# Placement of the PLE weight tiles in the weight stream, first-square accumulation on the Scalar engine, and a reordered first projection turn on the Vector engine

A Trainium2 kernel in raw Bass, reviewed for correctness before it was run.

## The reference

~~~python
import math
import jax, jax.numpy as jnp
from jax import lax
import numpy as np
D_MODEL = 1024
BATCH = 1
SEQ = 512
DEPTH = 2
N_MIXERS = 2
N_HEADS = 16
HEAD_DIM = D_MODEL // N_HEADS
ATTN_WIDTH = N_HEADS * HEAD_DIM
Q_BLOCK = 128
CONV_WIDTH = D_MODEL
CONV_TAPS = 3
PLE_DIM = 256
N_ATTN_LAYERS = (DEPTH + 1) // 2
N_CONV_LAYERS = DEPTH // 2
ATTN_IN_COLS = 4 * ATTN_WIDTH + N_HEADS
CONV_IN_COLS = 4 * CONV_WIDTH
RMS_EPS = 1e-6
kernel_name = "fox_shortconv_interleaved_hybrid"
def rmsnorm(x, g):
    xf = x.astype(jnp.float32)
    y = xf * lax.rsqrt(jnp.mean(xf * xf, axis=-1, keepdims=True) + RMS_EPS)
    return (y * g.astype(jnp.float32)).astype(x.dtype)
def fox_attention(q, k, v, log_f):
    b, s, h, dh = q.shape
    nb = s // Q_BLOCK
    scale = 1.0 / math.sqrt(dh)
    c = jnp.cumsum(log_f, axis=1)
    c_keys = jnp.transpose(c, (0, 2, 1))
    q_blocks = jnp.transpose(q.reshape(b, nb, Q_BLOCK, h, dh), (1, 0, 2, 3, 4))
    c_blocks = jnp.transpose(c.reshape(b, nb, Q_BLOCK, h), (1, 0, 3, 2))
    starts = jnp.arange(nb, dtype=jnp.int32) * Q_BLOCK
    k_pos = jnp.arange(s, dtype=jnp.int32)
    def one_block(args):
        qi, ci, start = args
        logits = jnp.einsum('bqhd,bkhd->bhqk', qi, k).astype(jnp.float32) * scale
        logits = logits + ci[..., :, None] - c_keys[:, :, None, :]
        q_pos = start + jnp.arange(Q_BLOCK, dtype=jnp.int32)
        causal = k_pos[None, :] <= q_pos[:, None]
        logits = jnp.where(causal[None, None], logits, -jnp.inf)
        probs = jax.nn.softmax(logits, axis=-1)
        return jnp.einsum('bhqk,bkhd->bqhd', probs.astype(v.dtype), v)
    out = lax.map(one_block, (q_blocks, c_blocks, starts))
    return jnp.transpose(out, (1, 0, 2, 3, 4)).reshape(b, s, h, dh)
def fox_mixer(h, w_in, b_f, w_out):
    b, s, _ = h.shape
    proj = h @ w_in
    q = proj[..., 0 * ATTN_WIDTH:1 * ATTN_WIDTH].reshape(b, s, N_HEADS, HEAD_DIM)
    k = proj[..., 1 * ATTN_WIDTH:2 * ATTN_WIDTH].reshape(b, s, N_HEADS, HEAD_DIM)
    v = proj[..., 2 * ATTN_WIDTH:3 * ATTN_WIDTH].reshape(b, s, N_HEADS, HEAD_DIM)
    z = proj[..., 3 * ATTN_WIDTH:4 * ATTN_WIDTH]
    f_logit = proj[..., 4 * ATTN_WIDTH:].astype(jnp.float32) + b_f.astype(jnp.float32)
    log_f = jax.nn.log_sigmoid(f_logit)
    o = fox_attention(q, k, v, log_f).reshape(b, s, ATTN_WIDTH)
    return (o * jax.nn.silu(z)) @ w_out
def causal_depthwise_conv(u, w):
    s = u.shape[1]
    u_pad = jnp.pad(u, ((0, 0), (CONV_TAPS - 1, 0), (0, 0)))
    y = u_pad[:, 0:s] * w[0]
    for tap in range(1, CONV_TAPS):
        y = y + u_pad[:, tap:tap + s] * w[tap]
    return y
def conv_mixer(h, w_in, conv_w, w_out):
    proj = h @ w_in
    gate_b = proj[..., 0 * CONV_WIDTH:1 * CONV_WIDTH]
    gate_c = proj[..., 1 * CONV_WIDTH:2 * CONV_WIDTH]
    h_in = proj[..., 2 * CONV_WIDTH:3 * CONV_WIDTH]
    z = proj[..., 3 * CONV_WIDTH:4 * CONV_WIDTH]
    y = gate_b * causal_depthwise_conv(gate_c * h_in, conv_w)
    return (y * jax.nn.silu(z)) @ w_out
def setup_inputs(seed: int = 0) -> dict:
    key = jax.random.key(seed)
    ks = jax.random.split(key, 16)
    f32 = jnp.float32
    d = D_MODEL
    x = jax.random.normal(ks[0], (BATCH, SEQ, d), f32)
    p = jax.random.normal(ks[1], (DEPTH, BATCH, SEQ, PLE_DIM), f32)
    attn_w_in = jax.random.normal(ks[2], (N_ATTN_LAYERS, d, ATTN_IN_COLS), f32) * d ** -0.5
    attn_b_f = jax.random.uniform(ks[3], (N_ATTN_LAYERS, N_HEADS), f32, 1.0, 4.0)
    attn_w_out = jax.random.normal(ks[4], (N_ATTN_LAYERS, ATTN_WIDTH, d), f32) * ATTN_WIDTH ** -0.5
    conv_w_in = jax.random.normal(ks[5], (N_CONV_LAYERS, d, CONV_IN_COLS), f32) * d ** -0.5
    conv_kernel = jax.random.normal(ks[6], (N_CONV_LAYERS, CONV_TAPS, CONV_WIDTH), f32) * CONV_TAPS ** -0.5
    conv_w_out = jax.random.normal(ks[7], (N_CONV_LAYERS, CONV_WIDTH, d), f32) * CONV_WIDTH ** -0.5
    norm_pre = 1.0 + 0.05 * jax.random.normal(ks[8], (DEPTH, d), f32)
    norm_post = 1.0 + 0.05 * jax.random.normal(ks[9], (DEPTH, d), f32)
    pe_norm = 1.0 + 0.05 * jax.random.normal(ks[10], (DEPTH, d), f32)
    pe_w_gate = jax.random.normal(ks[11], (DEPTH, d, d), f32) * d ** -0.5
    pe_w_proj = jax.random.normal(ks[12], (DEPTH, PLE_DIM, d), f32) * PLE_DIM ** -0.5
    return {"x": x, "p": p,
            "attn_w_in": attn_w_in, "attn_b_f": attn_b_f, "attn_w_out": attn_w_out,
            "conv_w_in": conv_w_in, "conv_kernel": conv_kernel, "conv_w_out": conv_w_out,
            "norm_pre": norm_pre, "norm_post": norm_post,
            "pe_norm": pe_norm, "pe_w_gate": pe_w_gate, "pe_w_proj": pe_w_proj}
def reference(x, p, attn_w_in, attn_b_f, attn_w_out, conv_w_in, conv_kernel, conv_w_out,
              norm_pre, norm_post, pe_norm, pe_w_gate, pe_w_proj):
    for i in range(DEPTH):
        h = rmsnorm(x, norm_pre[i])
        j = i // N_MIXERS
        if i % N_MIXERS == 0:
            y = fox_mixer(h, attn_w_in[j], attn_b_f[j], attn_w_out[j])
        else:
            y = conv_mixer(h, conv_w_in[j], conv_kernel[j], conv_w_out[j])
        x = x + rmsnorm(y, norm_post[i])
        gate = jax.nn.sigmoid(rmsnorm(x, pe_norm[i]) @ pe_w_gate[i])
        x = x + gate * (p[i] @ pe_w_proj[i])
    return x
_drawn_inputs = setup_inputs
def setup_inputs(seed=0):
    import zlib
    import numpy as np
    out = dict(_drawn_inputs(seed))
    spreads = {}
    factors = {'pe_norm': 5.23}
    for name, (base, spread) in spreads.items():
        noise = np.random.default_rng([zlib.crc32(name.encode()), seed]).standard_normal(out[name].shape)
        drawn = base * np.exp(spread * noise) if base else spread * noise
        out[name] = __import__('jax').numpy.asarray(drawn.astype(out[name].dtype))
    for name, factor in factors.items():
        out[name] = (out[name] * factor).astype(out[name].dtype)
    return out
~~~

## The kernel before

This version passed the check below.

Parts that the change does not touch are left out, as marked.

~~~python
from contextlib import ExitStack
import numpy as np
import concourse.bass as bass
from concourse import mybir
F32 = mybir.dt.float32
F32R = mybir.dt.float32r
ALU = mybir.AluOpType
ACT = mybir.ActivationFunctionType
P = 128
SEQ = 512
D = 1024
KT = D // P
TT = SEQ // P
HEADS = 16
DH = D // HEADS
PAIRS = HEADS // 2
PLE = 256
PLE_KT = PLE // P
TAPS = 3
EPS = 1e-6
MASKED = -1e30
RING = 4
RAW = 2
LOGIT_BUFS = 4
PT_STEP = (TT - 1) * P
PLE_STEPS = KT // 2
WIDE = 2
STEP_QKVZ = 0
TAIL_STEPS = 2 * (KT - 1) + PLE_STEPS
STEP_OUT = [STEP_QKVZ + 4 * PAIRS, STEP_QKVZ + 4 * PAIRS + TAIL_STEPS + 4 * KT]
STEP_PLE = [s + KT - 1 for s in STEP_OUT]
STEP_GATE = [s + PLE_STEPS for s in STEP_PLE]
STEP_CONV = STEP_OUT[0] + TAIL_STEPS
SLOT_QKVZ = 0
SLOT_OUT = [SLOT_QKVZ + 4 * PAIRS, SLOT_QKVZ + 4 * PAIRS + 6 * KT]
SLOT_GATE = [s + KT for s in SLOT_OUT]
SLOT_CONV = SLOT_GATE[0] + KT
SLOTS = SLOT_GATE[1] + KT
PLE_AFTER = 5
F_PART = 32
TR_BANKS = 3
POOL_TILES = [1, 4]
USE_V = 0
USE_T = -8
ACT_H = [0, 3 * KT]
ACT_U = [KT, 4 * KT]
ACT_G = [2 * KT, 5 * KT]
SCORE_AT = {0: 0, 1: 1, 2: 2, 3: 3, 6: 4, 7: 5, 8: 6, 9: 7}
TRANSPOSE_AT = {3: 0, 4: 1, 5: 2, 6: 3, 9: 4, 10: 5, 11: 6, 12: 7}
PV_AT = {8: 0, 13: 1}
SUM_AT = {9: 0, 14: 1}
WEIGHTS_AT = 2
V_AT = 14
GROUPS = 16
BEHIND = 3
def wait(eng, sem, count):
    if not isinstance(count, int) or count > 0:
        eng.wait_ge(sem, count)
def stream(slot):
    return slot + PLE_KT * sum(slot > s + PLE_AFTER for s in SLOT_OUT)
def tile_step(first, m):
    return first + m - (m > WIDE)
def trunk(nc, xT_in, pT_in, weights, f_in, b_f_in, pre_in, post_in, pe_in, taps_in, outT):
    negc_dram = nc.dram_tensor("negc_scratch", [HEADS, SEQ], F32).ap()
    ctx = ExitStack()
    with ctx:
        def sb(name, shape, dt=F32, at=ctx):
            return at.enter_context(nc.sbuf_tensor(name, shape, dt))
        def sem(name):
            return ctx.enter_context(nc.semaphore(name))
        xT = sb("xT", [P, KT, SEQ])
        act_hi = [sb(f"act{i}_hi", [P, KT, SEQ], F32R) for i in range(2)]
# ... lines 73 to 144 left out
        ps_pj = [ctx.enter_context(nc.psum_tensor(f"ps_pj{i}", [P, SEQ], F32)) for i in range(2)]
        ps_sc = [ctx.enter_context(nc.psum_tensor(f"ps_sc{i}", [P, SEQ], F32)) for i in range(2)]
        ps_tr = [ctx.enter_context(nc.psum_tensor(f"ps_tr{i}", [P, SEQ], F32)) for i in range(TR_BANKS)]
        ps_o = ctx.enter_context(nc.psum_tensor("ps_o", [P, SEQ], F32))
# ... lines 149 to 166 left out
        consts = sem("consts")
        mean_ready = sem("mean_ready")
        x_sq = sem("x_sq")
        x_acc = sem("x_acc")
        act_hi_done = sem("act_hi_done")
        act_ready = sem("act_ready")
        f_chain = sem("f_chain")
        f_act = sem("f_act")
        negc_stored = sem("negc_stored")
        bias_loaded = [sem(f"bias_loaded{h}") for h in range(2)]
        bias_ready = [sem(f"bias_ready{h}") for h in range(2)]
        q_hi_done = sem("q_hi_done")
        k_hi_done = sem("k_hi_done")
        qk_ready = sem("qk_ready")
        v_hi_done = sem("v_hi_done")
        z_tanh_done = sem("z_tanh_done")
        sc_done = sem("sc_done")
        logit_ready = sem("logit_ready")
        exp_done = sem("exp_done")
        rec_done = sem("rec_done")
        prob_ready = sem("prob_ready")
        pt_hi_done = sem("pt_hi_done")
        pv_done = sem("pv_done")
        o_half_done = sem("o_half_done")
        o_free = sem("o_free")
# ... lines 192 to 215 left out
        block = ctx.enter_context(nc.Block())
        def count(c, per, m0, jj):
            return c + per * m0 + 2 * per * jj
        def halved(c, per, m0, jj):
# ... lines 220 to 233 left out
        def _(sp):
            def load_slot(slot, place):
                wait(sp, w_ready, slot - RAW + 1)
                src = weights[bass.ds(slot, 1), :, :].rearrange("o p (k c) -> p (o k) c", c=P)
                sp.dma_start(w_raw[place % RAW][:], src).then_inc(w_loaded[place % RAW], 16)
            def load_bias(a, h):
                wait(sp, logit_ready, 8 * a - 8 + 4 * h + 4)
                for i in range(TT):
                    n = (i + 1) * P
# ... lines 243 to 287 left out
        def _(pool):
            nc.gpsimd.memset(ident[:], 0.0).then_inc(consts, 1)
            pool.wait_ge(consts, 1)
            nc.gpsimd.affine_select(out=ident[:], in_=ident[:], compare_op=ALU.not_equal, fill=1.0, base=0,
                                    pattern=[[-1, P]], channel_multiplier=1).then_inc(consts, 1)
            nc.gpsimd.memset(mean_f[:], 1.0 / D).then_inc(consts, 1)
            nc.gpsimd.memset(future[:], 0.0).then_inc(consts, 1)
            pool.wait_ge(consts, 4)
            nc.gpsimd.affine_select(out=future[:], in_=future[:], compare_op=ALU.is_ge, fill=MASKED, base=0,
                                    pattern=[[-1, P]], channel_multiplier=1).then_inc(consts, 1)
            pool.wait_ge(consts, 5)
            def weight_lo(slot, place):
                pool.wait_ge(w_hi_done, slot + stream(place) - place + 1)
                nc.gpsimd.tensor_tensor(w_lo[place % RING][:], w_raw[stream(place) % RAW][:], w_hi[place % RING][:],
                                        ALU.subtract).then_inc(w_ready, 1)
            def ple_weight_lo(l):
                for k in range(PLE_KT):
                    position = SLOT_OUT[l] + l * PLE_KT + PLE_AFTER + 1 + k
                    pool.wait_ge(w_hi_done, position + 1)
                    nc.gpsimd.tensor_tensor(w_ple_lo[:, k], w_raw[position % RAW][:].rearrange("p k c -> p (k c)"),
                                            w_ple_hi[:, k], ALU.subtract).then_inc(w_ready, 1)
            def mask(a, h):
                pool.wait_ge(bias_loaded[h], 64 * a + 64)
                for i in range(TT):
                    diagonal = bias[h][:, i, i * P:(i + 1) * P]
                    nc.gpsimd.tensor_tensor(diagonal, diagonal, future[:], ALU.add).then_inc(bias_ready[h], 1)
            def turn(m):
                weight_lo(3 + 4 * m, 3)
                weight_lo(4 + 4 * m, 4)
                mask(m, 0)
                weight_lo(5 + 4 * m, 5)
                weight_lo(6 + 4 * m, 6)
                mask(m, 1)
            pool.wait_ge(f_hi_done, 1)
            nc.gpsimd.tensor_tensor(f_w[:, :, F_PART:2 * F_PART], f_raw[:], f_w[:, :, 0:F_PART], ALU.subtract
                                    ).then_inc(f_ready, 1)
            for slot in range(3):
                weight_lo(slot, slot)
            with pool.Fori(0, PAIRS) as m:
                turn(m)
            def add_square(n):
                pool.wait_ge(sq_ready, n + 1)
                if n % KT == 0:
                    pool.wait_ge(acc_ready, n // KT + 1)
                    nc.gpsimd.tensor_copy(acc[:], sq[n % 2][:]).then_inc(acc_done, 1)
                else:
                    pool.wait_ge(acc_done, n)
                    nc.gpsimd.tensor_tensor(acc[:], acc[:], sq[n % 2][:], ALU.add).then_inc(acc_done, 1)
            for l in range(2):
                for m in range(KT):
                    weight_lo(SLOT_OUT[l] + m + 3, SLOT_OUT[l] + m + 3)
                    if m + 3 == PLE_AFTER:
                        ple_weight_lo(l)
                    add_square(3 * KT * l + m)
                pool.wait_ge(rs_ready, 3 * l + 2)
                for m in range(KT):
                    for i, tile in enumerate(POOL_TILES):
                        if m == 2 * i:
                            nc.gpsimd.tensor_tensor(t_b[i][:], yT[:, tile, :], rs[:], ALU.mult).then_inc(y_scaled, 1)
                    add_square(3 * KT * l + KT + m)
                    if m == 4:
                        weight_lo(SLOT_GATE[l] + 3, SLOT_GATE[l] + 3)
                for m in range(KT):
                    for slot in ([4, 5] if m == 0 else [m + 5]):
                        if slot < KT + 3 * (l == 0):
# ... lines 353 to 355 left out
                if l == 0:
                    with pool.Fori(0, KT) as m:
                        for j in range(4):
                            weight_lo(4 * m + SLOT_CONV + 3 + j, SLOT_CONV + 3 + j)
        @block.scalar
        def _(act):
            def weight_hi(slot, place):
                position = stream(place)
                act.wait_ge(w_loaded[position % RAW], 16 * (position // RAW + 1) + (16 // RAW) * (slot - place))
                if place >= RING:
                    act.wait_ge(pj_done, last_step(place - RING) + 1 + (slot - place))
                nc.scalar.copy(w_hi[place % RING][:], w_raw[position % RAW][:]).then_inc(w_hi_done, 1)
            def ple_weight_hi(l):
                for k in range(PLE_KT):
                    position = SLOT_OUT[l] + l * PLE_KT + PLE_AFTER + 1 + k
                    act.wait_ge(w_loaded[position % RAW], 16 * (position // RAW + 1))
                    nc.scalar.copy(w_ple_hi[:, k], w_raw[position % RAW][:].rearrange("p k c -> p (k c)")
                                   ).then_inc(w_hi_done, 1)
            act.wait_ge(f_loaded, 16)
            nc.scalar.copy(f_w[:, :, 0:F_PART], f_raw[:]).then_inc(f_hi_done, 1)
            act.wait_ge(g_loaded[0], 16)
            for k in range(KT):
                act.wait_ge(x_loaded[k], 16)
                nc.scalar.activation(act_hi[0][:, k, :], xT[:, k, :], ACT.Copy, scale=g_pre[:, 0, k:k + 1]
                                     ).then_inc(act_hi_done, 1)
                wait(act, x_acc, k - 1)
                nc.scalar.activation(sq[k % 2][:], xT[:, k, :], ACT.Square).then_inc(x_sq, 1)
                if k % 2 == 1 and k < 4:
                    weight_hi(k // 2, k // 2)
            def norm_sum(n):
                if n == 0:
                    act.wait_ge(x_acc, KT)
                else:
                    act.wait_ge(acc_done, KT * n)
                wait(act, st_done, n)
                nc.scalar.copy(acc_hi[:], acc[:]).then_inc(acc_hi_done, 1)
            def norm_root(n):
                act.wait_ge(st_done, n + 1)
                nc.scalar.activation(root[:], ps_o[:, 0:2 * TT:2], ACT.Sqrt, bias=EPS).then_inc(root_done, 1)
            def norm_spread(n):
                act.wait_ge(spread_done, n + 1)
                nc.scalar.copy(rs[:], ps_o[:]).then_inc(rs_ready, 1)
            act.wait_ge(f_done, 1)
            nc.scalar.copy(f_half[:], ps_sc[0][F_PART:F_PART + HEADS, :]).then_inc(f_half_done, 1)
            norm_sum(0)
            weight_hi(2, 2)
            norm_root(0)
            norm_spread(0)
            def score_exp(u, m0, jj):
                act.wait_ge(logit_ready, count(u + 1 - 8, 8, m0, jj))
                b, n = u % LOGIT_BUFS, (u % TT + 1) * P
                nc.scalar.activation(logit[b][:, 0:n], logit[b][:, 0:n], ACT.Exp, scale=-1.0, bias=nmax[:, b:b + 1],
                                     accum_out=rsum[:, b:b + 1]).then_inc(exp_done, 1)
            def pt_round(u, m0, jj):
                n = USE_T + 9 * m0 + u
                act.wait_ge(tr_done, count(USE_T + u + 1, 9, m0, jj))
                if u % TT == 0:
                    wait(act, pv_done, count(u // TT - 2, 2, m0, jj))
                i = u % TT
                nc.scalar.copy(causal(pt_hi, i), ps_tr[n % TR_BANKS][:, 0:(i + 1) * P].rearrange("p (k c) -> p k c", c=P)
                               ).then_inc(pt_hi_done, 1)
            def head_half(h, m0, jj):
                act.wait_ge(pv_done, count(h - 1, 2, m0, jj))
                wait(act, o_free, count(h + 1 - 4, 2, m0, jj))
                own, other = slice(h * DH, h * DH + DH), slice(DH - h * DH, 2 * DH - h * DH)
                nc.scalar.copy(o_half[own, :], ps_o[other, :]).then_inc(o_half_done, 1)
            def turn(m0, jj, project, attend):
                m = m0 + 2 * jj
                b = m0 % 2
                s = STEP_QKVZ + 4 * m0
                for g in range(GROUPS):
# ... lines 427 to 430 left out
                    if g == 1 and attend:
                        act.wait_ge(pj_free[(s - 1) % 2], halved(STEP_QKVZ - 1, 4, m0, jj) + 1)
                        nc.scalar.activation(z_tanh[:], scaled[1][:], ACT.Tanh, scale=0.5
                                             ).then_inc(z_tanh_done, 1)
                    if g in (4, 5) and project:
                        h = g - 4
                        act.wait_ge(pj_free[s % 2], halved(STEP_QKVZ, 4, m0, jj) + 1)
                        for r in range(2):
                            last = nc.scalar.copy(q_hi[b][h][r * DH:r * DH + DH, :], scaled[0][h * DH:h * DH + DH, :])
                        last.then_inc(q_hi_done, 1)
                    if g == 8 and project:
                        act.wait_ge(pj_free[(s + 1) % 2], halved(STEP_QKVZ + 1, 4, m0, jj) + 1)
                        for h in range(2):
                            own = slice(h * DH, h * DH + DH)
                            last = nc.scalar.copy(k_st[b][h][own, :], scaled[1][own, :])
                        last.then_inc(k_hi_done, 1)
                    if g % 4 == WEIGHTS_AT and project:
                        weight_hi(count(3 + g // 4, 4, m0, jj), 3 + 4 * m0 + g // 4)
                    if not attend and g == 3:
                        act.wait_ge(f_chain, 1)
                        nc.scalar.activation(f_ln[:], f_abs[:], ACT.Exp, scale=-1.0).then_inc(f_act, 1)
                        act.wait_ge(f_act, 1)
                        nc.scalar.activation(f_ln[:], f_ln[:], ACT.Ln, bias=1.0).then_inc(f_act, 1)
                    if attend and g in SUM_AT:
                        head_half(SUM_AT[g], m0, jj)
                    if g == V_AT and project:
                        n = USE_V
                        act.wait_ge(tr_done, count(USE_V + 1, 9, m0, jj))
                        wait(act, pv_done, count(0, 2, m0, jj))
                        dst = v_st[:].rearrange("p t (a b c) -> p t a b c", a=2, c=DH)
                        src = ps_tr[n % TR_BANKS][:].rearrange("p (t h c) -> p t h c", h=2, c=DH)
                        for h in range(2):
                            last = nc.scalar.copy(dst[:, :, h, h, :], src[:, :, h, :])
                        last.then_inc(v_hi_done, 1)
                    if attend and g == GROUPS - 1:
                        act.wait_ge(u_ready, m)
                        nc.scalar.copy(act_hi[1][:, bass.ds(m - 1, 1), :], o_u[:].rearrange("p (o c) -> p o c", o=1)
                                       ).then_inc(act_hi_done, 1)
            turn(0, 0, True, False)
            turn(1, 0, True, True)
            with act.Fori(0, (PAIRS - 2) // 2) as jj:
                turn(2, jj, True, True)
                turn(3, jj, True, True)
            turn(PAIRS, 0, False, True)
            def square(n, src):
                wait(act, acc_done, n - 1)
                nc.scalar.activation(sq[n % 2][:], src, ACT.Square).then_inc(sq_ready, 1)
            for l in range(2):
                a_g, a_h = act_hi[l], act_hi[1 - l]
                for m in range(KT):
                    weight_hi(SLOT_OUT[l] + m + 3, SLOT_OUT[l] + m + 3)
                    s = tile_step(STEP_OUT[l], m)
                    if m == WIDE:
                        act.wait_ge(wide_done, 2 * l + 1)
                        bank = ps_wide
                    else:
                        act.wait_ge(pj_done, s + 1)
                        bank = ps_pj[s % 2]
                    square(3 * KT * l + m, bank[:])
                    if m == 0:
                        act.wait_ge(g_loaded[2], 16)
                    last = nc.scalar.activation(yT[:, m, :], bank[:], ACT.Copy, scale=g_post[:, l, m:m + 1])
                    if m != WIDE:
                        last.then_inc(pj_free[s % 2], 1)
                    if m + 3 == PLE_AFTER:
                        ple_weight_hi(l)
                    if m == 6:
                        act.wait_ge(p_loaded, 16 * l + 16)
                        nc.scalar.copy(p_hi[:], p_in[:]).then_inc(p_hi_done, 1)
                norm_sum(3 * l + 1)
                norm_root(3 * l + 1)
                norm_spread(3 * l + 1)
                act.wait_ge(g_loaded[3], 16)
                def ple_copy(m):
                    s = STEP_PLE[l] + m
                    act.wait_ge(pj_done, s + 1)
                    nc.scalar.copy(pleT[:, m, :], ps_pj[s % 2][:]).then_inc(pj_free[s % 2], 1)
                ple_copy(0)
                ple_copy(1)
# ... lines 510 to 518 left out
                def gate_copy(m):
                    wait(act, g_scaled, KT * l + m - 1)
                    if m == WIDE:
                        act.wait_ge(wide_done, 2 * l + 2)
                        nc.scalar.copy(g_raw[m % 2][:], ps_wide[:]).then_inc(g_copied, 1)
                    else:
                        s = tile_step(STEP_GATE[l], m)
                        act.wait_ge(pj_done, s + 1)
                        nc.scalar.copy(g_raw[m % 2][:], ps_pj[s % 2][:]).then_inc(pj_free[s % 2], 1)
                def gate_weight(m):
                    if m < KT + 3 * (l == 0):
# ... lines 530 to 542 left out
                for m in range(KT):
# ... lines 544 to 547 left out
                    act.wait_ge(g_scaled, KT * l + m + 1)
                    nc.scalar.activation(t_b[m % 2][:], t_a[m % 2][:], ACT.Tanh, scale=0.5).then_inc(g_tanh, 1)
                    gate_next(m - 1)
                gate_next(KT - 1)
                if l == 0:
# ... lines 553 to 555 left out
                    with act.Fori(0, KT) as m:
# ... lines 557 to 559 left out
                        sz = STEP_CONV + 3
                        act.wait_ge(pj_free[sz % 2], sz // 2 + 1 + 2 * m)
                        nc.scalar.activation(cv_t[:], cv_z[:], ACT.Tanh, scale=0.5).then_inc(cz_tanh, 1)
                        act.wait_ge(cv_self, 6 * m + 6)
                        nc.scalar.copy(act_hi[0][:, bass.ds(m, 1), :], cv_z[:].rearrange("p (o c) -> p o c", o=1)
                                       ).then_inc(act_hi_done, 1)
        @block.vector
        def _(dve):
# ... lines 568 to 580 left out
            for k in range(KT):
# ... lines 582 to 586 left out
                if k == 0:
                    nc.vector.tensor_copy(acc[:], sq[0][:]).then_inc(x_acc, 1)
                else:
                    dve.wait_ge(x_acc, k)
                    nc.vector.tensor_tensor(acc[:], acc[:], sq[k % 2][:], ALU.add).then_inc(x_acc, 1)
            dve.wait_ge(f_half_done, 1)
            nc.vector.tensor_tensor(f_x[0][:], ps_sc[0][0:HEADS, :], f_half[:], ALU.add).then_inc(f_self, 1)
            norm(0)
            def f_logits():
                dve.wait_ge(f_self, 1)
                nc.vector.tensor_tensor(f_x[1][:], f_x[0][:], rs[0:HEADS, :], ALU.mult).then_inc(f_self, 1)
                dve.wait_ge(g_loaded[1], 16)
                dve.wait_ge(f_self, 2)
# ... lines 600 to 611 left out
            def score_logits(u, m0, jj):
                h, i, b, n = u // TT, u % TT, u % LOGIT_BUFS, (u % TT + 1) * P
                dve.wait_ge(sc_done, count(u + 1 - 8, 8, m0, jj))
                if i == 0:
                    dve.wait_ge(bias_ready[h], count(0, 4, m0, jj))
                if u >= LOGIT_BUFS:
                    dve.wait_ge(tr_done, count(USE_T + u - 4 + 1, 9, m0, jj))
                else:
                    wait(dve, tr_done, count(USE_T - 9 + u + 4 + 1, 9, m0, jj))
                nc.vector.memset(gap[:, b:b + 1], 0.0)
                nc.vector.tensor_tensor_reduce(out=logit[b][:, 0:n], in0=ps_sc[u % 2][:, 0:n], in1=bias[h][:, i, 0:n],
                                               scale=-1.0, scalar=3e38, op0=ALU.add, op1=ALU.min,
                                               accum_out=nmax[:, b:b + 1]).then_inc(logit_ready, 1)
            def normalise(u, m0, jj):
                b, n = u % LOGIT_BUFS, (u % TT + 1) * P
                dve.wait_ge(exp_done, count(u + 1 - 8, 8, m0, jj))
                nc.vector.reciprocal(rrec[:, b:b + 1], rsum[:, b:b + 1]).then_inc(rec_done, 1)
                dve.wait_ge(rec_done, count(u + 1 - 8, 8, m0, jj))
                nc.vector.tensor_scalar(logit[b][:, 0:n], logit[b][:, 0:n], rrec[:, b:b + 1], None, ALU.mult
                                        ).then_inc(prob_ready, 1)
            def pt_rest(u, m0, jj):
                n, i = USE_T + 9 * m0 + u, u % TT
                dve.wait_ge(pt_hi_done, count(u + 1 - 8, 8, m0, jj))
                nc.vector.tensor_tensor(causal(pt_lo, i), ps_tr[n % TR_BANKS][:, 0:(i + 1) * P].rearrange("p (k c) -> p k c", c=P),
                                        causal(pt_hi, i), ALU.subtract).then_inc(tr_free[n % TR_BANKS], 1)
            def head_sum(h, m0, jj):
                dve.wait_ge(o_half_done, count(h - 1, 2, m0, jj))
                own = slice(h * DH, h * DH + DH)
                nc.vector.tensor_tensor(o_u[own, :], ps_o[own, :], o_half[own, :], ALU.add).then_inc(o_free, 1)
            def turn(m0, jj, project, attend):
                m = m0 + 2 * jj
                b = m0 % 2
                s = STEP_QKVZ + 4 * m0
                for g in range(GROUPS):
                    for j, at in enumerate((4, 8, 12, 0)):
                        if g == at and (attend if j == 3 else project):
                            step = (s - 1 if j == 3 else s + j) % 2
                            dve.wait_ge(pj_done, count(STEP_QKVZ + (j + 1) % 4, 4, m0, jj))
                            nc.vector.scalar_tensor_tensor(scaled[j % 2][:], ps_pj[step][:], DH ** -0.5 if j == 0 else 1.0,
                                                           rs[:], ALU.mult, ALU.mult).then_inc(pj_free[step], 1)
                    if g == 4 and not attend:
                        f_logits()
                    if g == 6 and not attend:
                        f_sums()
                    if attend and g - 1 in SCORE_AT:
                        normalise(SCORE_AT[g - 1], m0, jj)
                    if attend and g in SCORE_AT:
                        score_logits(SCORE_AT[g], m0, jj)
                    if attend and g in TRANSPOSE_AT:
                        pt_rest(TRANSPOSE_AT[g], m0, jj)
                    if g == 2 and attend:
                        dve.wait_ge(z_tanh_done, m)
                        nc.vector.scalar_tensor_tensor(z_silu[:], z_tanh[:], 1.0, scaled[1][:], ALU.add, ALU.mult)
                    if g in (5, 6) and project:
                        h = g - 5
                        dve.wait_ge(q_hi_done, count(h + 1, 2, m0, jj))
                        for r in range(2):
                            part = slice(h * DH, h * DH + DH)
                            nc.vector.tensor_tensor(q_lo[b][h][r * DH:r * DH + DH, :], scaled[0][part, :],
                                                    q_hi[b][h][part, :], ALU.subtract)
                    if g == 9 and project:
                        dve.wait_ge(k_hi_done, m + 1)
                        for h in range(2):
                            own, other = slice(h * DH, h * DH + DH), slice(DH - h * DH, 2 * DH - h * DH)
                            last = nc.vector.tensor_tensor(k_st[b][h][other, :], scaled[1][own, :],
                                                           k_st[b][h][own, :], ALU.subtract)
                        last.then_inc(qk_ready, 1)
                    if attend and g in SUM_AT:
                        head_sum(SUM_AT[g], m0, jj)
                    if attend and g == GROUPS - 1:
                        dve.wait_ge(o_free, count(0, 2, m0, jj))
                        nc.vector.scalar_tensor_tensor(o_u[:], o_u[:], 0.5, z_silu[:], ALU.mult, ALU.mult
                                                       ).then_inc(u_ready, 1)
                    if g == GROUPS - 1 and project:
# ... lines 686 to 689 left out
                        for h in range(2):
                            last = nc.vector.tensor_tensor(dst[:, :, h, 1 - h, :], src[:, :, h, :],
                                                           dst[:, :, h, h, :], ALU.subtract)
                        last.then_inc(tr_free[n % TR_BANKS], 1)
                    if attend and g == GROUPS - 1:
                        dve.wait_ge(act_hi_done, m + KT)
                        tile = bass.ds(m - 1, 1)
                        nc.vector.tensor_tensor(act_lo[1][:, tile, :], o_u[:].rearrange("p (o c) -> p o c", o=1),
                                                act_hi[1][:, tile, :], ALU.subtract).then_inc(act_ready, 1)
            turn(0, 0, True, False)
            turn(1, 0, True, True)
# ... lines 701 to 709 left out
            for l in range(2):
                a_g, a_h = (act_hi[l], act_lo[l]), (act_hi[1 - l], act_lo[1 - l])
                dve.wait_ge(p_hi_done, l + 1)
                nc.vector.tensor_tensor(p_lo[:], p_in[:], p_hi[:], ALU.subtract).then_inc(p_ready, 1)
                norm(3 * l + 1)
                links = {}
# ... lines 716 to 801 left out
        def _(pe):
# ... lines 803 to 852 left out
            def turn(m0, jj, project, attend):
                b = m0 % 2
                for g in range(GROUPS):
# ... lines 856 to 880 left out
                    if project and (m0 > 0 or j >= 2):
# ... lines 882 to 886 left out
                        if g % 4 == 3:
                            end.then_inc(pj_done, 1)
                    elif not project and g < 2 * (KT - 1):
                        j, k = g // (KT - 1), g % (KT - 1)
                        s = STEP_OUT[0] + j
                        if k == 0:
                            pe.wait_ge(w_ready, SLOT_OUT[0] + j + 1)
                            pe.wait_ge(pj_free[s % 2], s // 2)
                        if j == 0:
                            pe.wait_ge(act_ready, ACT_U[0] + k + 1)
                        products(ps_pj[s % 2], SLOT_OUT[0] + j, act1, [k], 0, KT - 1)
                    if attend and g in PV_AT:
                        h = PV_AT[g]
                        n = USE_T + 4 * h + 3
                        pe.wait_ge(tr_free[n % TR_BANKS], tr_uses(n, m0, jj) + 1)
                        wait(pe, o_free, count(h - 2, 2, m0, jj))
                        for k in range(TT):
                            cols = slice(k * PT_STEP + k * P, k * PT_STEP + SEQ)
                            v = v_st[:, k, h * P:(h + 1) * P]
                            nc.tensor.matmul(ps_o[:, k * P:SEQ], v, pt_hi[:, cols], start=k == 0, stop=False)
                            last = nc.tensor.matmul(ps_o[:, k * P:SEQ], v, pt_lo[:, cols], start=False,
                                                    stop=k == TT - 1)
                        last.then_inc(pv_done, 1)
            turn(0, 0, True, False)
            turn(1, 0, True, True)
# ... lines 912 to 915 left out
            def weights_ready(slot, more=0):
                pe.wait_ge(w_ready, stream(slot) + 1 + more)
            def step(s, slot, a, tiles, from_k=0, between={}):
                weights_ready(slot)
                pe.wait_ge(pj_free[s % 2], s // 2)
                for k in range(from_k, KT):
                    if k in between:
                        between[k]()
                    pe.wait_ge(act_ready, tiles + k + 1)
                    end = products(ps_pj[s % 2], slot, a, [k], 0, KT - 1)
                end.then_inc(pj_done, 1)
            def side_by_side(s, slot, a, tiles, wide=False, between={}, from_k=0):
                for k in range(from_k, KT):
# ... lines 929 to 931 left out
                    for j in range(2):
                        if k == 0:
                            weights_ready(slot + j)
                            pe.wait_ge(pj_free[(s + j) % 2], (s + j) // 2)
                        end = products(ps_pj[(s + j) % 2], slot + j, a, [k], 0, KT - 1)
                        if k == KT - 1:
                            end.then_inc(pj_done, 1)
                    if wide:
                        if k == 0:
                            weights_ready(slot + WIDE)
                        end = products(ps_wide, slot + WIDE, a, [k], 0, KT - 1)
                        if k == KT - 1:
                            end.then_inc(wide_done, 1)
            for l in range(2):
                a_u, a_g = (act1, act0) if l == 0 else (act0, act1)
                if l == 0:
                    weights_ready(SLOT_OUT[l] + WIDE)
                    products(ps_wide, SLOT_OUT[l] + WIDE, a_u, range(KT - 1), 0, KT - 1)
                side_by_side(STEP_OUT[l], SLOT_OUT[l], a_u, ACT_U[l], True, from_k=(KT - 1) * (1 - l))
                for m in range(WIDE + 1, KT):
                    step(tile_step(STEP_OUT[l], m), SLOT_OUT[l] + m, a_u, ACT_U[l])
                pe.wait_ge(p_ready, l + 1)
                def ple_tile(bank, m):
                    w = [(w_ple_hi[:, k, m * P:(m + 1) * P], w_ple_lo[:, k, m * P:(m + 1) * P])
                         for k in range(PLE_KT)]
                    return products(bank, 0, (p_hi, p_lo), range(PLE_KT), 0, PLE_KT - 1, w)
                for m in range(PLE_STEPS, KT):
                    ple_tile(ps_ple[m - PLE_STEPS], m)
                    if m == KT - 2:
                        norm_sum(3 * l + 1)
                norm_spread(3 * l + 1)
                for m in range(PLE_STEPS):
                    s = STEP_PLE[l] + m
                    pe.wait_ge(pj_free[s % 2], s // 2)
                    ple_tile(ps_pj[s % 2], m).then_inc(pj_done, 1)
                side_by_side(STEP_GATE[l], SLOT_GATE[l], a_g, ACT_G[l], True,
                             {KT - 1: lambda: norm_sum(3 * l + 2)})
# ... lines 969 to 971 left out
                if l == 0:
                    side_by_side(STEP_CONV, SLOT_CONV, act1, ACT_H[1],
                                 between={KT - 2: lambda: norm_sum(3), KT - 1: lambda: norm_spread(3)})
                    def conv_steps(m, js):
                        for j in js:
                            s, slot = STEP_CONV + j, SLOT_CONV + j
                            weights_ready(slot, 4 * m)
                            pe.wait_ge(pj_free[s % 2], 2 * m + s // 2)
                            end = products(ps_pj[s % 2], slot, act1, range(KT), 0, KT - 1)
                            end.then_inc(pj_done, 1)
                    conv_steps(0, [2, 3])
                    with pe.Fori(1, KT) as m:
                        conv_steps(m, range(4))
def slots(w):
    n = w.shape[1] // P
    return w.reshape(KT, P, n, P).transpose(2, 1, 0, 3).reshape(n, P, D)
def weight_stream(attn_w_in, attn_w_out, conv_w_in, conv_w_out, pe_w_gate, pe_w_proj):
    qkvz = slots(attn_w_in[0][:, :4 * D]).reshape(4, PAIRS, P, D).transpose(1, 0, 2, 3).reshape(4 * PAIRS, P, D)
    bchz = slots(conv_w_in[0]).reshape(4, KT, P, D)
    chbz = bchz[[1, 2, 0, 3]].transpose(1, 0, 2, 3).reshape(4 * KT, P, D)
    tails = [[slots(w[0])[:PLE_AFTER + 1], pe_w_proj[i].reshape(PLE_KT, P, D), slots(w[0])[PLE_AFTER + 1:],
              slots(pe_w_gate[i])] for i, w in enumerate((attn_w_out, conv_w_out))]
    return np.concatenate([qkvz, *tails[0], chbz, *tails[1]])
def kernel(**inputs):
    import concourse.bacc as bacc
    from concourse.bass_utils import run_bass_kernel_spmd
    a = {name: np.asarray(value) for name, value in inputs.items()}
    by_feature = lambda v: v.reshape(-1, KT, P).transpose(2, 0, 1)
    arrays = {
        "in_xT": a["x"][0].T.reshape(KT, P, SEQ),
        "in_pT": a["p"][:, 0].transpose(0, 2, 1).reshape(2, PLE_KT, P, SEQ).transpose(0, 2, 1, 3),
        "in_weights": weight_stream(a["attn_w_in"], a["attn_w_out"], a["conv_w_in"], a["conv_w_out"],
                                    a["pe_w_gate"], a["pe_w_proj"]),
        "in_f_weights": np.pad(a["attn_w_in"][0][:, 4 * D:].reshape(KT, P, HEADS).transpose(1, 0, 2),
                               ((0, 0), (0, 0), (0, F_PART - HEADS))),
# ... lines 1007 to 1014 left out
    args = [nc.dram_tensor(name, v.shape, mybir.dt.from_np(v.dtype), kind="ExternalInput").ap()
            for name, v in arrays.items()]
    out = nc.dram_tensor("out_0", (KT, P, SEQ), F32, kind="ExternalOutput").ap()
# ... lines 1018 to 1021 left out
~~~

## The change

The two PLE projection tiles no longer sit next to each other in the weight stream. They are spread out, one after output slot 6 and one after slot 8, so the output projection is less delayed by their loading and splitting. The first square of each norm after the first is written straight into `acc` by the Scalar engine, which removes a Pool copy. In the first turn the K tile is scaled between the two halves of the forget-gate chain, so its PSUM bank is freed earlier, and a new semaphore `q_lo_done` keeps the Q buffer safe.

~~~diff
--- before.py
+++ after.py
@@ -35,9 +35,9 @@
 SLOT_OUT = [SLOT_QKVZ + 4 * PAIRS, SLOT_QKVZ + 4 * PAIRS + 6 * KT]
 SLOT_GATE = [s + KT for s in SLOT_OUT]
 SLOT_CONV = SLOT_GATE[0] + KT
 SLOTS = SLOT_GATE[1] + KT
-PLE_AFTER = 5
+PLE_AFTER = [6, 8]
 F_PART = 32
 TR_BANKS = 3
 POOL_TILES = [1, 4]
 USE_V = 0
@@ -56,9 +56,11 @@
 def wait(eng, sem, count):
     if not isinstance(count, int) or count > 0:
         eng.wait_ge(sem, count)
 def stream(slot):
-    return slot + PLE_KT * sum(slot > s + PLE_AFTER for s in SLOT_OUT)
+    return slot + sum(slot > s + after for s in SLOT_OUT for after in PLE_AFTER)
+def ple_stream(l, k):
+    return stream(SLOT_OUT[l] + PLE_AFTER[k]) + 1
 def tile_step(first, m):
     return first + m - (m > WIDE)
 def trunk(nc, xT_in, pT_in, weights, f_in, b_f_in, pre_in, post_in, pe_in, taps_in, outT):
     negc_dram = nc.dram_tensor("negc_scratch", [HEADS, SEQ], F32).ap()
@@ -175,8 +177,9 @@
         negc_stored = sem("negc_stored")
         bias_loaded = [sem(f"bias_loaded{h}") for h in range(2)]
         bias_ready = [sem(f"bias_ready{h}") for h in range(2)]
         q_hi_done = sem("q_hi_done")
+        q_lo_done = sem("q_lo_done")
         k_hi_done = sem("k_hi_done")
         qk_ready = sem("qk_ready")
         v_hi_done = sem("v_hi_done")
         z_tanh_done = sem("z_tanh_done")
@@ -299,14 +302,13 @@
             def weight_lo(slot, place):
                 pool.wait_ge(w_hi_done, slot + stream(place) - place + 1)
                 nc.gpsimd.tensor_tensor(w_lo[place % RING][:], w_raw[stream(place) % RAW][:], w_hi[place % RING][:],
                                         ALU.subtract).then_inc(w_ready, 1)
-            def ple_weight_lo(l):
-                for k in range(PLE_KT):
-                    position = SLOT_OUT[l] + l * PLE_KT + PLE_AFTER + 1 + k
-                    pool.wait_ge(w_hi_done, position + 1)
-                    nc.gpsimd.tensor_tensor(w_ple_lo[:, k], w_raw[position % RAW][:].rearrange("p k c -> p (k c)"),
-                                            w_ple_hi[:, k], ALU.subtract).then_inc(w_ready, 1)
+            def ple_weight_lo(l, k):
+                position = ple_stream(l, k)
+                pool.wait_ge(w_hi_done, position + 1)
+                nc.gpsimd.tensor_tensor(w_ple_lo[:, k], w_raw[position % RAW][:].rearrange("p k c -> p (k c)"),
+                                        w_ple_hi[:, k], ALU.subtract).then_inc(w_ready, 1)
             def mask(a, h):
                 pool.wait_ge(bias_loaded[h], 64 * a + 64)
                 for i in range(TT):
                     diagonal = bias[h][:, i, i * P:(i + 1) * P]
@@ -325,20 +327,17 @@
                 weight_lo(slot, slot)
             with pool.Fori(0, PAIRS) as m:
                 turn(m)
             def add_square(n):
-                pool.wait_ge(sq_ready, n + 1)
-                if n % KT == 0:
-                    pool.wait_ge(acc_ready, n // KT + 1)
-                    nc.gpsimd.tensor_copy(acc[:], sq[n % 2][:]).then_inc(acc_done, 1)
-                else:
+                if n % KT > 0:
+                    pool.wait_ge(sq_ready, n - n // KT)
                     pool.wait_ge(acc_done, n)
                     nc.gpsimd.tensor_tensor(acc[:], acc[:], sq[n % 2][:], ALU.add).then_inc(acc_done, 1)
             for l in range(2):
                 for m in range(KT):
                     weight_lo(SLOT_OUT[l] + m + 3, SLOT_OUT[l] + m + 3)
-                    if m + 3 == PLE_AFTER:
-                        ple_weight_lo(l)
+                    if m + 3 in PLE_AFTER:
+                        ple_weight_lo(l, PLE_AFTER.index(m + 3))
                     add_square(3 * KT * l + m)
                 pool.wait_ge(rs_ready, 3 * l + 2)
                 for m in range(KT):
                     for i, tile in enumerate(POOL_TILES):
@@ -364,14 +363,13 @@
                 act.wait_ge(w_loaded[position % RAW], 16 * (position // RAW + 1) + (16 // RAW) * (slot - place))
                 if place >= RING:
                     act.wait_ge(pj_done, last_step(place - RING) + 1 + (slot - place))
                 nc.scalar.copy(w_hi[place % RING][:], w_raw[position % RAW][:]).then_inc(w_hi_done, 1)
-            def ple_weight_hi(l):
-                for k in range(PLE_KT):
-                    position = SLOT_OUT[l] + l * PLE_KT + PLE_AFTER + 1 + k
-                    act.wait_ge(w_loaded[position % RAW], 16 * (position // RAW + 1))
-                    nc.scalar.copy(w_ple_hi[:, k], w_raw[position % RAW][:].rearrange("p k c -> p (k c)")
-                                   ).then_inc(w_hi_done, 1)
+            def ple_weight_hi(l, k):
+                position = ple_stream(l, k)
+                act.wait_ge(w_loaded[position % RAW], 16 * (position // RAW + 1))
+                nc.scalar.copy(w_ple_hi[:, k], w_raw[position % RAW][:].rearrange("p k c -> p (k c)")
+                               ).then_inc(w_hi_done, 1)
             act.wait_ge(f_loaded, 16)
             nc.scalar.copy(f_w[:, :, 0:F_PART], f_raw[:]).then_inc(f_hi_done, 1)
             act.wait_ge(g_loaded[0], 16)
             for k in range(KT):
@@ -472,10 +470,14 @@
                 turn(2, jj, True, True)
                 turn(3, jj, True, True)
             turn(PAIRS, 0, False, True)
             def square(n, src):
-                wait(act, acc_done, n - 1)
-                nc.scalar.activation(sq[n % 2][:], src, ACT.Square).then_inc(sq_ready, 1)
+                if n % KT == 0:
+                    act.wait_ge(acc_ready, n // KT + 1)
+                    nc.scalar.activation(acc[:], src, ACT.Square).then_inc(acc_done, 1)
+                else:
+                    wait(act, acc_done, n - 1)
+                    nc.scalar.activation(sq[n % 2][:], src, ACT.Square).then_inc(sq_ready, 1)
             for l in range(2):
                 a_g, a_h = act_hi[l], act_hi[1 - l]
                 for m in range(KT):
                     weight_hi(SLOT_OUT[l] + m + 3, SLOT_OUT[l] + m + 3)
@@ -491,10 +493,10 @@
                         act.wait_ge(g_loaded[2], 16)
                     last = nc.scalar.activation(yT[:, m, :], bank[:], ACT.Copy, scale=g_post[:, l, m:m + 1])
                     if m != WIDE:
                         last.then_inc(pj_free[s % 2], 1)
-                    if m + 3 == PLE_AFTER:
-                        ple_weight_hi(l)
+                    if m + 3 in PLE_AFTER:
+                        ple_weight_hi(l, PLE_AFTER.index(m + 3))
                     if m == 6:
                         act.wait_ge(p_loaded, 16 * l + 16)
                         nc.scalar.copy(p_hi[:], p_in[:]).then_inc(p_hi_done, 1)
                 norm_sum(3 * l + 1)
@@ -641,19 +643,27 @@
             def turn(m0, jj, project, attend):
                 m = m0 + 2 * jj
                 b = m0 % 2
                 s = STEP_QKVZ + 4 * m0
+                def scale(j):
+                    bank = (s + j) % 2
+                    dve.wait_ge(pj_done, count(STEP_QKVZ + j + 1, 4, m0, jj))
+                    nc.vector.scalar_tensor_tensor(scaled[j % 2][:], ps_pj[bank][:], DH ** -0.5 if j == 0 else 1.0,
+                                                   rs[:], ALU.mult, ALU.mult).then_inc(pj_free[bank], 1)
                 for g in range(GROUPS):
-                    for j, at in enumerate((4, 8, 12, 0)):
-                        if g == at and (attend if j == 3 else project):
-                            step = (s - 1 if j == 3 else s + j) % 2
-                            dve.wait_ge(pj_done, count(STEP_QKVZ + (j + 1) % 4, 4, m0, jj))
-                            nc.vector.scalar_tensor_tensor(scaled[j % 2][:], ps_pj[step][:], DH ** -0.5 if j == 0 else 1.0,
-                                                           rs[:], ALU.mult, ALU.mult).then_inc(pj_free[step], 1)
+                    if g == 0 and attend:
+                        scale(-1)
+                    if g == 4 and project:
+                        scale(0)
                     if g == 4 and not attend:
                         f_logits()
-                    if g == 6 and not attend:
+                        scale(1)
                         f_sums()
+                    if g == 8 and project and attend:
+                        scale(1)
+                    if g == 12 and project:
+                        dve.wait_ge(q_lo_done, m + 1)
+                        scale(2)
                     if attend and g - 1 in SCORE_AT:
                         normalise(SCORE_AT[g - 1], m0, jj)
                     if attend and g in SCORE_AT:
                         score_logits(SCORE_AT[g], m0, jj)
@@ -666,10 +676,12 @@
                         h = g - 5
                         dve.wait_ge(q_hi_done, count(h + 1, 2, m0, jj))
                         for r in range(2):
                             part = slice(h * DH, h * DH + DH)
-                            nc.vector.tensor_tensor(q_lo[b][h][r * DH:r * DH + DH, :], scaled[0][part, :],
-                                                    q_hi[b][h][part, :], ALU.subtract)
+                            last = nc.vector.tensor_tensor(q_lo[b][h][r * DH:r * DH + DH, :], scaled[0][part, :],
+                                                           q_hi[b][h][part, :], ALU.subtract)
+                        if h == 1:
+                            last.then_inc(q_lo_done, 1)
                     if g == 9 and project:
                         dve.wait_ge(k_hi_done, m + 1)
                         for h in range(2):
                             own, other = slice(h * DH, h * DH + DH), slice(DH - h * DH, 2 * DH - h * DH)
@@ -950,8 +962,9 @@
                 side_by_side(STEP_OUT[l], SLOT_OUT[l], a_u, ACT_U[l], True, from_k=(KT - 1) * (1 - l))
                 for m in range(WIDE + 1, KT):
                     step(tile_step(STEP_OUT[l], m), SLOT_OUT[l] + m, a_u, ACT_U[l])
                 pe.wait_ge(p_ready, l + 1)
+                pe.wait_ge(w_ready, ple_stream(l, PLE_KT - 1) + 1)
                 def ple_tile(bank, m):
                     w = [(w_ple_hi[:, k, m * P:(m + 1) * P], w_ple_lo[:, k, m * P:(m + 1) * P])
                          for k in range(PLE_KT)]
                     return products(bank, 0, (p_hi, p_lo), range(PLE_KT), 0, PLE_KT - 1, w)
@@ -988,11 +1001,15 @@
 def weight_stream(attn_w_in, attn_w_out, conv_w_in, conv_w_out, pe_w_gate, pe_w_proj):
     qkvz = slots(attn_w_in[0][:, :4 * D]).reshape(4, PAIRS, P, D).transpose(1, 0, 2, 3).reshape(4 * PAIRS, P, D)
     bchz = slots(conv_w_in[0]).reshape(4, KT, P, D)
     chbz = bchz[[1, 2, 0, 3]].transpose(1, 0, 2, 3).reshape(4 * KT, P, D)
-    tails = [[slots(w[0])[:PLE_AFTER + 1], pe_w_proj[i].reshape(PLE_KT, P, D), slots(w[0])[PLE_AFTER + 1:],
-              slots(pe_w_gate[i])] for i, w in enumerate((attn_w_out, conv_w_out))]
-    return np.concatenate([qkvz, *tails[0], chbz, *tails[1]])
+    tails = []
+    for i, w in enumerate((attn_w_out, conv_w_out)):
+        tail = list(slots(w[0])) + list(slots(pe_w_gate[i]))
+        for k in reversed(range(PLE_KT)):
+            tail.insert(PLE_AFTER[k] + 1, pe_w_proj[i][k * P:(k + 1) * P])
+        tails.append(np.stack(tail))
+    return np.concatenate([qkvz, tails[0], chbz, tails[1]])
 def kernel(**inputs):
     import concourse.bacc as bacc
     from concourse.bass_utils import run_bass_kernel_spmd
     a = {name: np.asarray(value) for name, value in inputs.items()}
~~~

## The check

The check is the build for the chip, then a run in the instruction-level simulator with its race detector on. The run must end, and the outputs must be finite and agree with the reference within bounds. The ways it can end:

A. it passes
B. a data race: two accesses to the same memory (SBUF, PSUM or DRAM) that nothing orders, a PSUM bank conflict among them
C. a semaphore race: a wait that different increments can meet, or an increment or clear that is not ordered with a wait and can change what the wait sees
D. deadlock or hang: instructions wait on each other for ever, whether the build finds the cycle, the simulator stops, or the run times out
E. NaN or inf turns up in an output or on the way
F. wrong values: finite, but they differ from the reference by more than the check allows
G. a read of memory that was never written or still holds another tile's data, or an access out of bounds
H. the build refuses the kernel: no space, an operand or instruction that the hardware rules do not allow, or a check of the builder such as low-precision accumulation
I. the chip stops the program with an error

## The review, before the run

**Stream positions.** With `SLOT_OUT = [32, 80]`, slot +6 of layer l maps to position OUT+6+2l. PLE tile 0 is at OUT+7+2l, slot +7 at +8, slot +8 at +9, PLE tile 1 at +10 and slot +9 at +11.
- On the host, `tail.insert(PLE_AFTER[k] + 1, ...)` runs with k reversed, at index 9 and then 7. It produces the same order, 18 tiles per tail and 100 in all, as before.
- The Scalar engine and Pool both run the PLE step right after slot m+3, at m=3 and m=5. Consumption therefore follows stream order, and `w_hi_done`, `w_ready` and the two-deep `w_raw` ring stay aligned.
- From m=6 on, the positions needed equal the old ones. The conv loop's offset is still a constant 2, because its last slot is OUT[1]+2.

**PLE weights to PE.** Tile 1 now follows gate slot 0, so the output steps no longer imply it is ready. The new line `pe.wait_ge(w_ready, ple_stream(l, PLE_KT - 1) + 1)` waits for 43 and 93. These are the exact counts after Pool's second PLE subtraction, and they cover the hi half through `w_hi_done`. There is no cycle: the Scalar engine reaches m=5 from earlier `pj_done` counts, and the `p_ready` wait just above already needs its m=6. Overwriting `w_ple_hi` in layer 1 comes long after layer 0's PLE steps, through `pj_done`.

**`acc`, `sq`, `acc_done`, `sq_ready`.**
- After square n, `sq_ready` has been incremented n+1−(n//8+1) = n−n//8 times, which is Pool's wait. For n=25 that is 22.
- `acc_done` still reaches n+1 after item n.
- `acc_done` now has two incrementing engines, but the increments form a chain. Scalar's increment at n=8 follows `norm_sum(1)`, which waited for 8, and Pool's next add waits for 9.
- The Scalar write of `acc` waits for `acc_ready`, the same guard Pool used. `norm_root` of the preceding norm has already waited for statistics that need that read, so this cannot stall for ever.
- Reuse of `sq[n % 2]` is covered by `acc_done >= n-1`. Square 1 has no wait, but `norm_sum(0)` waited for `x_acc` 8.

**Vector turn.** `scale(-1)` gives bank 1, `scaled[1]` and a `pj_done` count of 4·m0+8·jj, the same as the old j=3. The other three values of j also match. The order of increments on each `pj_free` bank is unchanged.
- In turn 0, `f_logits()` comes before `scale(1)`, so Scalar's g=3 wait on `f_chain` is served.
- `f_sums()` needs `f_act` from that same group. Scalar reaches it without needing `q_lo` or K.
- `scale(1)` needs `pj_done` 2, from the first two projections. PE's turn skips those steps when m0=0, so they are issued beforehand.

**`scaled[0]` reuse.** Formerly `scale(1)` at g=8, followed by the K copy and `k_hi_done`, ordered the `q_lo` reads before V overwrote the buffer. In turn 0 that chain no longer covers them, because `scale(1)` precedes `q_lo`. `dve.wait_ge(q_lo_done, m + 1)` replaces it, with one increment per projecting turn on the last of four in-order subtractions. Turn m sees exactly m+1, inside the Fori loop too. The final turn neither increments nor waits.

**`scaled[1]` reuse.** The first write has no earlier reader. The K readers wait for `pj_free[1]`, then `k_hi_done`. In later turns `z_tanh_done` and `k_hi_done` order the overwrites behind Scalar's reads as before.

**PSUM.** Reading bank 1 earlier in turn 0 is safe. PE's Z step waits for `pj_free[1]`, and the read waits for `pj_done`.

**Numerics.** The arithmetic is unchanged. A Scalar fp32 square replaces a square plus a copy.

**Least trust.** The turn-0 reorder deserves the least. The bodies of `f_sums` and the allocations are not shown, and shared memory between the forget-gate buffers and `scaled[1]` or `k_st` would now matter. An unshown wait on `sq_ready` with the old count would also break. Nothing visible suggests either.

Chances: A 0.87, B 0.05, C 0.01, D 0.03, E 0.005, F 0.015, G 0.01, H 0.005, I 0.005.

Forecast: A

## The result

The version passed the check.

## An earlier try

An earlier version of this change failed with a data race:

~~~text
RaceCondition: Single-core race (core 0)
WRITE(scaled0) without proper synchronization with prior op READ(scaled0) which is DVE instruction #31, but this WRITE is only synchronized with DVE instructions through #28.
Prior Instruction I-1537 : DVE TensorTensor out=[dt.float32r@q_lo00_set+32768:[[512, 64], [1, 512]]] in=[dt.float32@scaled0_set:[[512, 64], [1, 512]], dt.float32r@q_hi00_set:[[512, 64], [1, 512]]] op=AluOpType.subtract 
Current Instruction I-1545 : DVE TensorScalarPtr wait:S[pj_done]>=3 out=[dt.float32@scaled0_set:[[512, 128], [1, 512]]] in=[dt.float32@ps_pj0_set:[[512, 128], [1, 512]], 1, dt.float32@rs_set:[[512, 128], [1, 512]]] op0=AluOpType.mult reverse0=False op1=AluOpType.mult reverse1=False apply_transpose=False is_tensor_scalar_addr=False is_scalar_tensor_tensor=True is_tensor_tensor_scan=False negate_second_output=False  update:S[pj_free0]++1
~~~

From that version to this one:

~~~diff
--- before.py
+++ after.py
@@ -172,18 +172,19 @@
         x_acc = sem("x_acc")
         act_hi_done = sem("act_hi_done")
         act_ready = sem("act_ready")
         f_chain = sem("f_chain")
         f_act = sem("f_act")
         negc_stored = sem("negc_stored")
         bias_loaded = [sem(f"bias_loaded{h}") for h in range(2)]
         bias_ready = [sem(f"bias_ready{h}") for h in range(2)]
         q_hi_done = sem("q_hi_done")
+        q_lo_done = sem("q_lo_done")
         k_hi_done = sem("k_hi_done")
         qk_ready = sem("qk_ready")
         v_hi_done = sem("v_hi_done")
         z_tanh_done = sem("z_tanh_done")
         sc_done = sem("sc_done")
         logit_ready = sem("logit_ready")
         exp_done = sem("exp_done")
         rec_done = sem("rec_done")
         prob_ready = sem("prob_ready")
@@ -654,35 +655,38 @@
                     if g == 4 and project:
                         scale(0)
                     if g == 4 and not attend:
                         f_logits()
                         scale(1)
                         f_sums()
                     if g == 8 and project and attend:
                         scale(1)
                     if g == 12 and project:
+                        dve.wait_ge(q_lo_done, m + 1)
                         scale(2)
                     if attend and g - 1 in SCORE_AT:
                         normalise(SCORE_AT[g - 1], m0, jj)
                     if attend and g in SCORE_AT:
                         score_logits(SCORE_AT[g], m0, jj)
                     if attend and g in TRANSPOSE_AT:
                         pt_rest(TRANSPOSE_AT[g], m0, jj)
                     if g == 2 and attend:
                         dve.wait_ge(z_tanh_done, m)
                         nc.vector.scalar_tensor_tensor(z_silu[:], z_tanh[:], 1.0, scaled[1][:], ALU.add, ALU.mult)
                     if g in (5, 6) and project:
                         h = g - 5
                         dve.wait_ge(q_hi_done, count(h + 1, 2, m0, jj))
                         for r in range(2):
                             part = slice(h * DH, h * DH + DH)
-                            nc.vector.tensor_tensor(q_lo[b][h][r * DH:r * DH + DH, :], scaled[0][part, :],
-                                                    q_hi[b][h][part, :], ALU.subtract)
+                            last = nc.vector.tensor_tensor(q_lo[b][h][r * DH:r * DH + DH, :], scaled[0][part, :],
+                                                           q_hi[b][h][part, :], ALU.subtract)
+                        if h == 1:
+                            last.then_inc(q_lo_done, 1)
                     if g == 9 and project:
                         dve.wait_ge(k_hi_done, m + 1)
                         for h in range(2):
                             own, other = slice(h * DH, h * DH + DH), slice(DH - h * DH, 2 * DH - h * DH)
                             last = nc.vector.tensor_tensor(k_st[b][h][other, :], scaled[1][own, :],
                                                            k_st[b][h][own, :], ALU.subtract)
                         last.then_inc(qk_ready, 1)
                     if attend and g in SUM_AT:
                         head_sum(SUM_AT[g], m0, jj)
@@ -953,18 +957,19 @@
             for l in range(2):
                 a_u, a_g = (act1, act0) if l == 0 else (act0, act1)
                 if l == 0:
                     weights_ready(SLOT_OUT[l] + WIDE)
                     products(ps_wide, SLOT_OUT[l] + WIDE, a_u, range(KT - 1), 0, KT - 1)
                 side_by_side(STEP_OUT[l], SLOT_OUT[l], a_u, ACT_U[l], True, from_k=(KT - 1) * (1 - l))
                 for m in range(WIDE + 1, KT):
                     step(tile_step(STEP_OUT[l], m), SLOT_OUT[l] + m, a_u, ACT_U[l])
                 pe.wait_ge(p_ready, l + 1)
+                pe.wait_ge(w_ready, ple_stream(l, PLE_KT - 1) + 1)
                 def ple_tile(bank, m):
                     w = [(w_ple_hi[:, k, m * P:(m + 1) * P], w_ple_lo[:, k, m * P:(m + 1) * P])
                          for k in range(PLE_KT)]
                     return products(bank, 0, (p_hi, p_lo), range(PLE_KT), 0, PLE_KT - 1, w)
                 for m in range(PLE_STEPS, KT):
                     ple_tile(ps_ple[m - PLE_STEPS], m)
                     if m == KT - 2:
                         norm_sum(3 * l + 1)
                 norm_spread(3 * l + 1)
~~~

## Which parts matter

Each of these was run through the same check:

- the change without its part at lines 495 to 656 (from `if m + 3 == PLE_AFTER:`) of the kernel before: read memory that it had not written, or went out of bounds ("RuntimeError: Attempt to read data for sbuf tensor w_ple_hi (id: 59) accessed memory that's potentially conflicting with /   - z_tanh (line 70, ")

## Why

The most fragile place was the reuse of `scaled[0]` in the first projection turn, and the earlier try decides it. The reported write waits for `pj_done` 3. For `scale(2)` the count is 3 + 4·m0 + 8·jj, so this is turn 0. The prior read writes `q_lo00` at offset 32768, which is 64 rows of 512, so it is the `h=0`, `r=1` subtraction.

In the passing kernel before the change, the scaling that is now `scale(1)`, written there as the j=1 case, ran at g=8, after the `q_lo` subtractions at g=5 and g=6. Its `pj_free` increment let Scalar copy K, and the `k_hi_done` wait at g=9 came back to Vector. That detour covered the reads of `scaled[0]`, although it was written for K.

With `scale(1)` moved up in turn 0, the detour covers only `scale(1)` and what preceded it. The `q_lo` reads fall outside it, and program order on one engine did not satisfy the race detector. The new version has `last.then_inc(q_lo_done, 1)` on the last subtraction and `dve.wait_ge(q_lo_done, m + 1)` before `scale(2)`. Turns 0 to 7 project, each adding one, so the counts 1 to 8 are exact. Later turns still call `scale(1)` at g=8, which fits a report from turn 0.

The second place is the moved PLE tiles. Scalar and Pool must split them at the same stream positions. In the left-out run, Scalar kept `if m + 3 == PLE_AFTER`. An integer never equals a list, so `w_ple_hi` was never written.

Pool's wait for tile 0 is `ple_stream(0, 0) + 1` = 40. Without the PLE copies, the 40th `w_hi_done` increment comes from slot 39, so Pool could pass and read unwritten memory. The error names that tensor, though the printed text does not name the reader. That part also contained the Vector reorder, so the run says nothing about the reorder alone.

The message names `z_tanh` as a possible conflict for the same memory. Vector's last read of `z_tanh` precedes its `u_ready` increment. Scalar waits for that at `act.wait_ge(u_ready, m)` before the tail begins, so its PLE write at m=3 comes after that read.

The third place is PE's use of PLE tile 1, now at position 42 in layer 0 and 92 in layer 1, behind the last output slot. The line `pe.wait_ge(w_ready, ple_stream(l, PLE_KT - 1) + 1)` waits for 43 and 93. Without it, `p_ready` would still cover the high half through Scalar's m=6. Nothing visible would cover tile 1 of `w_ple_lo` before the first `ple_tile` (not run). The earlier try lacked this line too, but its report is of a race on `scaled0`.

The fourth place is the accumulator. Square 0 of each norm after the first goes straight to `acc`, so `sq_ready` grows seven in each of these norms, and Pool's `n - n // KT` matches: 7 at n=7, 8 at n=9.

The old `n + 1` would have failed at n=7 (not run). Pool at `add_square(7)`, ahead of its `rs_ready` wait, would need 8 with 7 given. Scalar, past `square(7)` and at `norm_sum(1)`, would wait for `acc_done` 8. Each would then wait for the other.

The evidence does not isolate the accumulator change, the PE wait or the placement of `f_sums()`. The passing run shows only that together they hold.

## On a chip

No chip run is shown. The Trainium skill's "VectorE: DVE Perf Modes" page reports stale same-engine read-after-write without a semaphore, but the hazard in the earlier try was a write after a read, so nothing shown tells whether silicon would have gone wrong there. Nothing shown tells whether the reordering saves time either.

## The review in hindsight

The forecast was right. The deciding step was the `scaled[0]` paragraph. It said that formerly the later `scale(1)`, the K copy and `k_hi_done` ordered the `q_lo` reads, and that "In turn 0 that chain no longer covers them, because `scale(1)` precedes `q_lo`". The earlier try failed on exactly this pair of accesses, in that turn. The review then counted one increment per projecting turn against `m + 1`, which closed the suspicion.

It also worked out 43 and 93 for the PE wait and checked the new `sq_ready` count. Both agree with the code, though no run isolates either.

It gave least trust to the turn-0 reorder, which is where the earlier try broke. Its remark on shared memory concerned the forget-gate buffers and `scaled[1]` or `k_st`; nothing shown settles that pair. The left-out run's message names a different one, `z_tanh` beside `w_ple_hi`, which the review did not trace, but the allocations are not printed. No real flaw in its reasoning shows.

## What to carry to other kernels

When an instruction is moved earlier, list every buffer whose reuse was ordered by a semaphore round trip that starts at that instruction, including buffers the round trip was not written for. Reads that now come after it lose that cover, even on the same engine. Check the first, special trip of the loop separately, since the order may differ there. When a position constant changes type or meaning, update every engine that compares against it, because a wait can be met by another tile's increment while the expected write never happened.
